# A change to a kernel

A Trainium2 kernel in raw Bass. Each change is traced through the code before it is run; then its result is given, and at the end why.

## The inputs

From the reference program:

~~~python
D_MODEL = 1024
BATCH = 1
SEQ = 512
DEPTH = 1
CHUNK = 64
EPS = 1e-6
D_MIX = D_MODEL
D_A = D_MIX // 2
A_HEADS = 4
A_HEAD_DIM = D_A // A_HEADS
GMLP_BLOCK = 128
D_B = D_MIX - D_A
B_HEADS = 4
B_KEY_DIM = D_B // B_HEADS
B_VAL_DIM = D_B // B_HEADS
D_BK = B_HEADS * B_KEY_DIM
D_BV = B_HEADS * B_VAL_DIM
D_IN = 2 * D_A + 2 * D_BK + 2 * D_BV
N_GROUPS = 4
EXPERTS_PER_GROUP = 8
N_EXPERTS = N_GROUPS * EXPERTS_PER_GROUP
TOP_K_IN_GROUP = 2
D_EXPERT = D_MODEL // 2
MOE_BLOCK = 256
DEPTH_2 = 2
N_MIXERS = 4
CONV_WIDTH = 3
CONV_DIM = D_MODEL
DIL_WINDOWS = (128, 512, 2048)
DIL_RATES = (1, 4, 16)
DIL_HEADS = 8
DIL_HEAD_DIM = D_MODEL // DIL_HEADS
DIL_DIM = DIL_HEADS * DIL_HEAD_DIM
SWA_HALF = 128
SWA_Q_HEADS = 16
SWA_KV_HEADS = 4
SWA_HEAD_DIM = 64
SWA_DIM = SWA_Q_HEADS * SWA_HEAD_DIM
DIFF_HEADS = 8
DIFF_HEAD_DIM = D_MODEL // (2 * DIFF_HEADS)
DIFF_DIM = DIFF_HEADS * 2 * DIFF_HEAD_DIM
Q_BLOCK = 128
ROPE_THETA = 10000.0
NORM_EPS = 1e-6
SUBLN_EPS = 1e-5
def setup_inputs(seed=0):
    out = dict(first_inputs(seed))
    for name, value in second_inputs(seed + 1).items():
        if name != "x":
            out[name + "_2"] = value
    return out
def setup_inputs(seed=0):
    import zlib
    import numpy as np
    out = dict(_drawn_inputs(seed))
    spreads = {}
    factors = {'gmlp_v_gain': 2.936,
     'hgrn_lower_bounds': 4.022,
     'b_group_router': 6.424,
     'b_expert_router': 3.454,
     'norm_g_2': 5.666,
     'final_g_2': 2.822}
    for name, (base, spread) in spreads.items():
        noise = np.random.default_rng([zlib.crc32(name.encode()), seed]).standard_normal(out[name].shape)
        drawn = base * np.exp(spread * noise) if base else spread * noise
        out[name] = __import__('jax').numpy.asarray(drawn.astype(out[name].dtype))
    for name, factor in factors.items():
        out[name] = (out[name] * factor).astype(out[name].dtype)
    return out
~~~

## The kernel

This version passes the check below. Parts that the changes do not touch are left out, as marked.

~~~python
from contextlib import ExitStack
import numpy as np
import concourse.bass as bass
from concourse import mybir
F32 = mybir.dt.float32
F32R = mybir.dt.float32r
BF = mybir.dt.bfloat16
I32 = mybir.dt.int32
ALU = mybir.AluOpType
ACT = mybir.ActivationFunctionType
AX = mybir.AxisListType
D = 1024
NE = 32
CAP = 64
NOV = 12
NBLK = 2 * NE + NOV
NSLOT = NBLK * CAP
RING = 4
EPS = 1e-6
P_IN, P_OUT, P_MOE, P_C0, P_CO, P_DIL, P_DO, N_PANELS = 0, 6, 8, 104, 112, 114, 130, 132
# ... lines 21 to 33 stand in the diff
cc tt0 xr cv y zc tm
sw ra rb qk z vc vt vk scr att fl pt av
# ... lines 36 to 38 left out
def cno(i, n):
    return 4 * i + n if i < P_MOE else 33 + 4 * (i - P_C0) + n
C_WR = 32
def done(c):
    return c + 1 if c < C_WR else c
def program(nc, A, out):
    ctx = ExitStack()
    with ctx:
        def sb(name, shape, dt=F32):
            return ctx.enter_context(nc.sbuf_tensor(name, shape, dt))
        S = {n: ctx.enter_context(nc.semaphore("s_" + n)) for n in SEMS}
        s_rows = [ctx.enter_context(nc.semaphore(f"s_rows{p}")) for p in range(4)]
        s_un = [ctx.enter_context(nc.semaphore(f"s_un{p}")) for p in range(4)]
        s_slot = [ctx.enter_context(nc.semaphore(f"s_slot{j}")) for j in range(9)]
        s_yg = [ctx.enter_context(nc.semaphore(f"s_yg{m}")) for m in range(8)]
        ring = sb("ring", [128, RING, 4096])
        hres = sb("hres", [128, 4, D])
        cols = sb("cols", [128, N_COLS])
        ident = sb("ident", [128, 128])
        ones = sb("ones", [128, 128])
        sm = sb("sm", [128, 64])
        gate = sb("gate", [128, 2, D])
        mcol = sb("mcol", [128, 2, 2, 8])
        AR = 16896
# ... lines 63 to 69 stand in the diff
                ("NH", [128, 8, 512]), ("NL", [128, 8, 512]), ("WH", [128, 2, 1024]), ("WL", [128, 2, 1024]))]
        op_a = operands("a_")
        top.close()
        spare = top.enter_context(nc.sbuf_tensor("spare", [128, 3, 4096], F32))
        top.close()
# ... lines 75 to 81 stand in the diff
            v = ar[:, off:off + n]
            if len(shape) == 2:
                v = v.rearrange("p (a b) -> p a b", a=shape[0])
            if len(shape) == 3:
                v = v.rearrange("p (a b c) -> p a b c", a=shape[0], b=shape[1])
            return v
# ... lines 88 to 91 left out
        def bc(a, *shape):
            return a.to_broadcast(list(shape))
        def last(a):
            return a.rearrange("p (a o) -> p a o", o=1)
        def mid(a):
            return a.rearrange("p (o a) -> p o a", o=1)
        slots = [ring[:, j, :] for j in range(RING)] + [area(4096, 4096), area(0, 4096)] + [spare[:, j, :] for j in range(3)]
        place, former, landing = {}, {}, {}
        def settle(i, s):
# ... lines 101 to 110 stand in the diff
        for i in range(P_C0, N_PANELS):
            settle(i, free_ring[(i - P_C0) % RING])
# ... lines 113 to 129 left out
        gz = gate[:, :, :].rearrange("p a b -> p (a b)")
        vg = area(16384, 512)
        scm = V_[:, 3, :]
        dec = sm[:, 32:64]
        lb, oml = sm[:, 8:12], sm[:, 12:16]
        mx, e0, e1 = sm[:, 16:20], sm[:, 20:24], sm[:, 24:28]
# ... lines 136 to 142 stand in the diff
        def small(*shape):
            v = area(o_r[0], *shape)
# ... lines 145 to 173 stand in the diff
        xg, xT, sg, hh = three(0, 1024), three(1024, 8, 64), three(1536, 256), three(1792, 256)
        hT, ysb = three(2048, 2, 128), three(2304, 512)
        x0c = area(10248, 4, D)
        yg = [area(1024 * j, 1024) for j in range(8)]
# ... lines 178 to 196 left out
        U_IN, U_RT, U_PK, U_DL, U_END = 0, 5, 10, 22, 27
# ... lines 198 to 200 left out
        def tile_done(i, j):
            if i in FEAT or j == 3:
                return S["wdone"], done(cno(i, j))
            return S["tok"], 3 * TOKENS.index(i) + j + 1
        def tensor_program(pe):
            def mm(o, l, m, start, stop):
                return pe.matmul(o, l, m, start=start, stop=stop, skip_group_check=True)
# ... lines 208 to 215 left out
            def lead_panel(i, ops, nb, banks):
                NH, NL, WH, WL = ops
                for k in range(8):
                    pe.wait_ge(S["nh"], nb + k + 1)
                    for j in range(2):
                        c = cno(i, j)
                        h, lo = chunk_dst(WH, c, True), chunk_dst(WL, c, True)
# ... lines 223 to 234 left out
            def feature_tiles(i, ops, banks, js, bank_free):
                NH, NL, WH, WL = ops
                for j in js:
                    c = cno(i, j)
                    h, lo = chunk_dst(WH, c, True), chunk_dst(WL, c, True)
# ... lines 240 to 251 left out
            def token_panel(i, ops, b, nb=None):
                NH, NL, WH, WL = ops
                for n, ch in enumerate(ORDER.get(i, (0, 1, 2, 3))):
                    c = cno(i, n)
                    h, lo = chunk_dst(WH, c, False), chunk_dst(WL, c, False)
# ... lines 257 to 371 left out
                t.then_inc(S["gm_pe"], 1)
# ... lines 373 to 387 stand in the diff
            pe.wait_ge(S["hi"], C_WR + 1)
            pe.wait_ge(S["lo"], C_WR + 1)
            for k in range(8):
# ... lines 391 to 393 left out
                mm(ps[:, 3, :], h_[:, k, :], NL[:, k, :], False, False)
                t = mm(ps[:, 3, :], lo_[:, k, :], NH[:, k, :], False, k == 7)
            t.then_inc(S["rt_pe"], 1)
            pe.wait_ge(S["lt"], 1)
# ... lines 398 to 405 stand in the diff
                o = ps[:, 5, j * 32:(j + 1) * 32]
                mm(o, trib, Mb[:, j, :], True, j == 0)
                for q in range(j):
                    mm(o, oneb, Mb[:, q, :], False, q == j - 1)
# ... lines 410 to 419 stand in the diff
                    t = pe.transpose(ps[:, b, k * 64:(k + 1) * 64], xg[s][0:64, k * 128:(k + 1) * 128],
# ... lines 421 to 437 left out
            n_over, second = read_ctl(pe)
# ... lines 439 to 461 left out
                    pe.sem_inc(S["o_tx"], 1)
# ... lines 463 to 531 left out
            pe.wait_ge(S["cv"], 8)
# ... lines 533 to 542 stand in the diff
            def scores(h, p):
# ... lines 544 to 590 left out
            for h in range(8):
# ... lines 592 to 595 left out
                def behind(j, h=h):
                    proj_free(8 * h + 4 + j - 2)
# ... lines 598 to 630 left out
        def scalar_program(act):
            def hi(i, n):
                c = C_WR if n is None else cno(i, n)
                feat = n is None or i in FEAT
                if c in (33, 34):
                    act.wait_ge(S["m_d2"], NE)
                    act.wait_ge(S["o_d2"], NE)
                elif c >= 2:
                    act.wait_ge(S["wdone"], done(c - 2))
                if n is None:
                    act.wait_ge(S["rt_w"], 16)
                elif n == 0:
                    act.wait_ge(s_slot[place[i]], landing[i])
                buf = (op_a if c <= C_WR else op_b)[2]
                act.activation(chunk_dst(buf, c, feat), chunk_src(i, n), ACT.Copy).then_inc(S["hi"], 1)
# ... lines 646 to 650 left out
            def unit(x, ub, ready):
                def squares(p):
                    ready(p)
                    act.activation(x[:, p, :], hres[:, p, :], ACT.Square,
                                   accum_out=rs[:, p:p + 1]).then_inc(s_un[p], 1)
                def root(p):
                    act.wait_ge(s_un[p], ub + 2)
                    act.activation(rs[:, p:p + 1], rs[:, p:p + 1], ACT.Sqrt).then_inc(s_un[p], 1)
                def scaled(p):
                    act.wait_ge(s_un[p], ub + 4)
                    act.activation(x[:, p, :], hres[:, p, :], ACT.Copy, scale=rs[:, p:p + 1]).then_inc(s_un[p], 1)
                squares(0)
                root(0)
                root(1)
                scaled(0)
                squares(2)
                root(2)
                root(3)
                scaled(2)
# ... lines 670 to 676 left out
            def turned_shift(ops, l, natural, tb, nb, tmps):
                def shifted(k):
# ... lines 679 to 684 left out
                    act.activation(o, src, ACT.Identity, scale=mcol[:, l, 0, k:k + 1],
                                   bias=mcol[:, l, 1, k:k + 1]).then_inc(S["tta"], 1)
# ... lines 687 to 703 left out
            act.dma_start(vg, row(R_VG, 512)).then_inc(S["vgain"], 16)
            act.wait_ge(S["lb"], 3)
            act.activation(sm[:, 20:28], sm[:, 20:28], ACT.Exp).then_inc(S["lb"], 1)
            for j in range(4):
                if j < 2:
                    hi(0, j + 2)
# ... lines 710 to 716 stand in the diff
            for h in range(4):
# ... lines 718 to 723 left out
            hi(2, 1)
            hi(2, 2)
            exps(T_, "t", 0)
# ... lines 727 to 733 stand in the diff
            hi(3, 1)
            exps(B_, "kd", 0)
            hi(3, 2)
            hi(3, 3)
# ... lines 738 to 759 left out
            def squares(name, a, p):
                act.activation(sq[:, p, :], a[:, p, :], ACT.Square).then_inc(S[name], 1)
# ... lines 762 to 782 left out
            act.wait_ge(S["wdone"], done(cno(5, 3)))
            for m, k in enumerate((4, 5, 6, 7, 0, 1, 2, 3)):
                act.wait_ge(S["gm_pe"], 4 + m + 1)
# ... lines 786 to 799 stand in the diff
            act.activation(GL, GL, ACT.Exp).then_inc(S["rt_act"], 1)
            act.wait_ge(S["gexp"], 2)
            act.activation(ex, t1_, ACT.Exp).then_inc(S["rt_act"], 1)
# ... lines 803 to 809 left out
            n_over, second = read_ctl(act)
            act.wait_ge(S["tab"], 1)
            act.wait_ge(S["xn"], 16)
            for n in range(NE):
# ... lines 814 to 823 left out
                with act.Else():
                    if n:
                        act.wait_ge(S["o_sg"], n)
                    act.sem_inc(S["o_sg"], 1)
                act.wait_ge(S["m_d1"], n + 1)
                if n >= 2:
                    act.wait_ge(S["m_d2"], n - 1)
# ... lines 831 to 837 stand in the diff
                    if n:
                        act.wait_ge(S["o_d2"], n)
# ... lines 840 to 846 stand in the diff
                        act.wait_ge(S["o_ht"], n)
                        act.wait_ge(S["o_y"], n)
                    act.sem_inc(S["o_ht"], 1)
                    act.sem_inc(S["o_y"], 1)
            for j in range(NOV):
                with act.If(n_over > j):
                    act.wait_ge(S["o_up"], NE + j + 1)
                    silu_gate(2, 1).then_inc(S["o_sg"], 1)
# ... lines 855 to 863 stand in the diff
            act.activation(sm[0:1, 60:61], ones[0:1, 0:1], ACT.Sqrt)
            def pk_root(p, a, n):
                act.wait_ge(s_un[p], U_PK + n)
                act.activation(a[:, p:p + 1], a[:, p:p + 1], ACT.Sqrt).then_inc(s_un[p], 1)
            def pk_squares(p, a, n):
                act.wait_ge(s_un[p], U_PK + n)
                act.activation(x0c[:, p, :], hres[:, p, :], ACT.Square, accum_out=a[:, p:p + 1]).then_inc(s_un[p], 1)
# ... lines 871 to 938 left out
            def rope(h, i, j, r):
# ... lines 940 to 1007 left out
        def vector_program(dve):
# ... lines 1009 to 1015 left out
            def next_lo(i, n):
                if n < 3:
                    lo(i, n + 1)
                elif i + 1 not in (P_MOE, N_PANELS):
                    lo(i + 1, 0)
            def mean_square(p, a, ub):
                dve.wait_ge(s_un[p], ub + 1)
                dve.tensor_scalar(a[:, p:p + 1], a[:, p:p + 1], 1.0 / D, EPS, ALU.mult, ALU.add).then_inc(s_un[p], 1)
            def inverse(p, a, ub):
                dve.wait_ge(s_un[p], ub + 3)
                dve.reciprocal(a[:, p:p + 1], a[:, p:p + 1]).then_inc(s_un[p], 1)
            def squares(p, x):
                dve.tensor_tensor_reduce(out=x[:, p, :], in0=hres[:, p, :], in1=hres[:, p, :], scale=1.0, scalar=0.0,
                                         op0=ALU.mult, op1=ALU.add, accum_out=rs[:, p:p + 1]).then_inc(s_un[p], 1)
            def unit(x, ub, ready):
                def scaled(p):
                    dve.wait_ge(s_un[p], ub + 4)
                    dve.tensor_scalar(x[:, p, :], hres[:, p, :], rs[:, p:p + 1], None, ALU.mult).then_inc(s_un[p], 1)
                mean_square(0, rs, ub)
                inverse(0, rs, ub)
                ready(1)
                squares(1, x)
                mean_square(1, rs, ub)
                inverse(1, rs, ub)
                mean_square(2, rs, ub)
                inverse(2, rs, ub)
                scaled(1)
                ready(3)
                squares(3, x)
                mean_square(3, rs, ub)
                inverse(3, rs, ub)
                scaled(3)
# ... lines 1048 to 1142 left out
            for h in range(4):
                dve.wait_ge(S["qe"], h + 1)
# ... lines 1145 to 1167 stand in the diff
                    for a in range(2):
# ... lines 1169 to 1178 left out
            dve.wait_ge(S["kt_pe"], 4)
# ... lines 1180 to 1190 stand in the diff
                return a.rearrange("p (a o) -> p a o", o=1).to_broadcast([128, 16, 128])
            def head_sums(name, a):
                dve.wait_ge(S[name], 4)
                dve.tensor_reduce(a, by_head(sq), AX.X, ALU.add).then_inc(S[name], 1)
# ... lines 1195 to 1223 left out
            for m, k in enumerate((4, 5, 6, 7, 0, 1, 2, 3)):
                gain = 1.0 if k < 4 else cols[:, C_OG + k - 4:C_OG + k - 3]
                dve.wait_ge(S["nh"], N_MIX + m + 1)
                dve.scalar_tensor_tensor(out=op_a[1][:, k, :].rearrange("d (p i) -> d i p", p=4),
# ... lines 1228 to 1233 stand in the diff
                                  ALU.add).then_inc(S["mpd"], 1)
                dve.tensor_tensor(mcol[:, l, 0, :], ps[:, 0, 8:16], cols[:, C_BM + 16 * l + 8:C_BM + 16 * l + 16],
                                  ALU.add).then_inc(S["mpd"], 1)
                dve.wait_ge(S["mpd"], 5 * l + 2)
                dve.scalar_tensor_tensor(out=mcol[:, l, 0, :], in0=mcol[:, l, 0, :], scalar=1.0,
                                         in1=cols[:, C_NG + 8 * l:C_NG + 8 * l + 8], op0=ALU.add,
                                         op1=ALU.mult).then_inc(S["mpd"], 1)
                dve.wait_ge(S["bias"], 16 * l + 16)
                for c in range(2):
# ... lines 1243 to 1280 stand in the diff
            def behind():
                if at["sem"]:
                    dve.wait_ge(S[at["sem"]], at["n"][at["sem"]])
            def signals(t, sem="rx"):
                t.then_inc(S[sem], 1)
                at["n"][sem] += 1
                at["sem"] = sem
            dve.wait_ge(S["rt_pe"], 1)
            signals(dve.tensor_scalar(lt[0:36, :], ps[0:36, 3, :], cols[0:36, C_RB:C_RB + 1], None, ALU.add), "lt")
# ... lines 1290 to 1310 left out
            signals(dve.tensor_tensor(GL, GL, bc(last(gm), 128, 4, 4), ALU.subtract), "gexp")
# ... lines 1312 to 1323 left out
            signals(dve.tensor_tensor(Mb, OO[:, 0:4, :], OO[:, 4:8, :], ALU.add), "mb")
# ... lines 1325 to 1367 left out
            behind()
            signals(dve.tensor_scalar(blk_f.bitcast(I32), slot_i, 6, None, ALU.arith_shift_right))
            behind()
            signals(dve.tensor_copy(gs8, blk_f.bitcast(I32)))
# ... lines 1372 to 1387 stand in the diff
            behind()
            signals(dve.reciprocal(t1_, t1_))
            behind()
# ... lines 1391 to 1402 stand in the diff
            dve.wait_ge(S["m_tx"], 1)
# ... lines 1404 to 1539 left out
                        dve.tensor_tensor(h, q, h, ALU.add).then_inc(S["hres"], 1)
# ... lines 1541 to 1547 left out
            def rope(h, i, j, r):
# ... lines 1549 to 1558 left out
            def softmax(h, p):
                a, x, k, tl = 4 * h + p, Sb[p % 2], st[p % 2], p * 128
                m0 = mask[:, (3 - p) * 128:(3 - p) * 128 + 512]
# ... lines 1562 to 1616 left out
            for p in range(4):
                dve.wait_ge(s_un[p], U_END + 4)
                dve.scalar_tensor_tensor(out=res[:, p, :], in0=hres[:, p, :], scalar=rs[:, p:p + 1], in1=fg2,
                                         op0=ALU.mult, op1=ALU.mult).then_inc(s_un[p], 1)
        def gpsimd_program(pool):
            pool.memset(ones[:, :], 1.0).then_inc(S["const"], 1)
            pool.memset(ident[:, :], 0.0).then_inc(S["const"], 1)
# ... lines 1624 to 1635 stand in the diff
                pool.affine_select(out=v, in_=v, compare_op=ALU.is_ge, fill=0.0, base=0, pattern=[[0, 4], [1, 128]],
                                   channel_multiplier=-1).then_inc(S["gm"], 1)
                pool.wait_ge(S["gm"], h + 1)
# ... lines 1639 to 1653 stand in the diff
                pool.wait_ge(s_un[p], U_RT + 5)
            pool.iota(ii[:, 0:32], pattern=[[-1, 32]], base=32, channel_multiplier=0).then_inc(S["pc"], 1)
            pool.wait_ge(S["pc"], 1)
            pool.tensor_copy(rev, ii[:, 0:32]).then_inc(S["pc"], 1)
            pool.wait_ge(S["pc"], 2)
            pool.iota(ii[:, 32:32 + NBLK], pattern=[[1, NBLK]], base=0, channel_multiplier=0).then_inc(S["pc"], 1)
            pool.wait_ge(S["pc"], 3)
            pool.tensor_copy(i_n, ii[:, 32:32 + NBLK]).then_inc(S["pc"], 1)
            pool.tensor_scalar(e64, ii[:, 32:64], 64.0, None, ALU.mult).then_inc(S["pc"], 1)
# ... lines 1663 to 1671 stand in the diff
            pool.affine_select(out=trib, in_=trib, compare_op=ALU.is_gt, fill=0.0, base=0, pattern=[[1, 128]],
                               channel_multiplier=-1).then_inc(S["pc"], 1)
# ... lines 1674 to 1702 stand in the diff
                        pool.wait_ge(S["o_tx"], NE)
# ... lines 1704 to 1726 stand in the diff
                sp.dma_start(hres[:, p, :], x_v[:, p, :]).then_inc(s_rows[p], 16)
            def load(i):
                q = former[i]
                if q is not None:
                    if q < P_MOE or q >= P_C0:
                        sp.wait_ge(S["lo"], cno(q, 3) + 1)
                    else:
                        n, m = (q - P_MOE) // 3, (q - P_MOE) % 3
# ... lines 1735 to 1772 stand in the diff
                    if i < P_C0:
# ... lines 1774 to 1795 stand in the diff
                            bass.ds(e0_ + k, 1), :, :].rearrange("o p c -> p o c"))
# ... lines 1797 to 1801 left out
                    expert(0, 0).then_inc(S["v_w0"], 16)
# ... lines 1803 to 1817 stand in the diff
                load(i)
            for p in range(4):
                sp.wait_ge(S["hres"], 16)
            sp.dma_start(gate[:, 0, :], A["rope"]).then_inc(S["rope"], 16)
            sp.dma_start(mask, A["mask"]).then_inc(S["rope"], 16)
# ... lines 1823 to 1839 left out
def lay_out(x, w):
# ... lines 1841 to 1866 left out
    cols = np.concatenate([
# ... lines 1868 to 1890 left out
def kernel(**inputs):
# ... lines 1892 to 1897 left out
    for name in _INS:
        arrays[f"in_{name}_dram"] = m[name]
        args[name] = nc.dram_tensor(f"in_{name}_dram", m[name].shape, mybir.dt.from_np(m[name].dtype),
                                    kind="ExternalInput").ap()
# ... lines 1902 to 1905 left out
~~~

## The check

Each version is built for the chip and then run in the instruction-level simulator with its race detector on. The run must end, and the outputs must be finite and agree with the reference within bounds. A version can fail by a data race, a semaphore race, a deadlock, NaN or inf, wrong values, a read of memory that it has not written, or a refusal by the build. The simulator fills memory that was never written with NaN and refuses most reads of bytes that still belong to an earlier tile. The race detector takes semaphore waits and drains, with what follows from them, as order. Queue order serves between TensorE's matmuls and transposes, except in the row-tile case below; on another engine it does not order a compute instruction's write after an earlier compute instruction's read, whatever the distance. It also counts as data races, when nothing orders them, two engines on one PSUM bank and 32-partition quadrant, reads included; two matmuls from different row tiles of one tiling mode into one bank and quadrant; and two Pool instructions in which different Q7 cores both read or both write the same 16 partitions, the cores being counted from each operand's start partition. A wait on an engine's compute instruction covers its earlier compute instructions. Most reads of SBUF or PSUM bytes last written under another tensor's name are refused, padding included.

## Change 1, to the kernel above

~~~diff
--- before.py
+++ after.py
@@ -21,13 +21,13 @@
 C_G1, C_G2, C_LB, C_BS, C_CK, C_NG, C_BM, C_C, C_OG, C_RB, C_PW, N_COLS = 0, 8, 16, 24, 28, 52, 68, 100, 108, 112, 113, 145
 R_VG, R_FG, R_FG2, R_BG, N_ROWS = 0, 512, 1536, 2560, 4608
 SEMS = """
-const gm yzero cols ws wsm vgain bias rt_w fgain rope xn
+const gm xz cols ws wsm vgain bias rt_w fgain rope xn
 hi lo wdone tok turn nh nl tta ttd
 lb q fsig f lf k scm b t e qe ke kd dec qb g i
 kt_pe kt sc_pe sce scm_po st sta ot obe vvt uev hv ho gm_pe ga
 cs md hres mp mpd
-rt_pe rt_act lt mb jb ctl ovx wts12 tab gexp pc rx
-wm0 wm1 wm2 wm3 wn0 wn1
+rt_pe rt_act lt mb jb ctl wts12 tab gexp pc rx
+wm0 wm1 wm2
 g0 g1 m_tx m_xt m_up m_sg m_hh m_d1 m_ht m_d2 m_y y0 y1
 o_g o_tx o_xt o_up o_sg o_hh o_d1 o_ht o_d2 o_y oy
 v_w0 v_w1
@@ -63,7 +63,7 @@
         ar = sb("ar", [128, AR])
         wsT = sb("wsT", [128, 4, 128])
         cs = sb("cs", [128, 8])
-        rt = sb("rt", [128, 112])
+        rt = sb("rt", [128, 184])
         top = ExitStack()
         def operands(name):
             return [top.enter_context(nc.sbuf_tensor(name + n, shape, F32R)) for n, shape in (
@@ -75,7 +75,7 @@
         op_b = operands("b_")
         ps = ctx.enter_context(nc.psum_tensor("ps", [128, 8, 512], F32))
         xn_d = nc.dram_tensor("xn_scratch", [512, D], F32, kind="Internal").ap()
-        y_d = nc.dram_tensor("y_scratch", [NSLOT, D], F32, kind="Internal").ap()
+        y_d = nc.dram_tensor("y_scratch", [2048, 512], F32, kind="Internal").ap()
         def area(off, *shape):
             n = int(np.prod(shape))
             assert off + n <= AR, (off, shape)
@@ -101,10 +101,10 @@
             former[i] = max((p for p in place if place[p] == s), default=None)
             place[i] = s
             landing[i] = 16 * sum(1 for p in place if place[p] == s)
-        for i, j in enumerate((0, 1, 2, 3, 0, 1, 0, 1)):
-            settle(i, j)
-        for i, j in enumerate((2, 4, 0, 1, 5, 6, 7, 8, 3)):
-            settle(P_MOE + i, j)
+        for i in range(P_MOE + 4):
+            settle(i, i % 4)
+        for i in range(P_MOE + 4, P_MOE + 9):
+            settle(i, i - P_MOE)
         for i in range(P_MOE + 9, P_C0):
             settle(i, place[i - 9])
         free_ring = [place[p] for p in range(P_C0 - 9, P_C0) if place[p] < RING]
@@ -136,7 +136,7 @@
         rv, ro = sm[:, 16:32], sm[:, 0:16]
         rs, rs2 = sm[:, 0:4], sm[:, 4:8]
         xs = area(0, 4, D)
-        acc0, mb0 = ring[:, 3, 0:3072], [ring[:, 2, 1024 * j:1024 * j + 1024] for j in range(4)]
+        acc0, mb0 = area(13824, 3072), [area(9216 + 1536 * j, 1536) for j in range(3)]
         acc1, mb1 = area(10248, 3072), [area(13320, 1024), area(14344, 1024)]
         stg = area(8192, 8, 128)
         o_r = [8192]
@@ -145,29 +145,27 @@
             o_r[0] += int(np.prod(shape))
             return v
         lt, GL, EL = small(512), small(4, 4), small(4, 32)
-        rev, e64, thr = small(32), small(32), small(8)
+        rev, e64, ji, thr = small(32), small(32), small(16), small(8)
         gs8 = small(8)
         iot, i_n, blk_f, lo_f, sl_f = small(32 + NBLK), small(NBLK), small(8), small(8), small(8)
-        Jm, Bm = small(8, 64), small(8, NBLK)
+        Jm, Bm, slot = small(8, 128), small(8, NBLK), small(128)
         sc1, EM, POS, CNT = small(4, 32), small(4, 32), small(4, 32), small(32)
         OO = small(8, 32)
         X = small(8, 32)
-        gm, gs, g4 = small(4), small(4), small(4, 4)
-        m1, m2, gp, t1_, ex = [sm[:, 32 + 4 * j:36 + 4 * j] for j in range(5)]
+        gm, gs, m1, m2, g4 = small(4), small(4), small(4), small(4), small(4, 4)
         sec, flg = small(32), small(2)
-        nov, ovo, c7 = small(32), small(32), small(32, 7)
-        pc, sc_, vc = small(8), small(8), small(8)
-        w_flat = wsT[:, :, :].rearrange("p a b -> p (a b)")
-        oc, incl, ji = w_flat[:, 0:384].rearrange("p (a b) -> p a b", a=NOV), w_flat[:, 384:416], w_flat[:, 416:432]
+        nov, incl, ovo, c7 = small(32), small(32), small(32), small(32, 7)
+        pc, sc_, vc, oc = small(8), small(8), small(8), small(16, 32)
         Mb = small(64).bitcast(BF).rearrange("p (a b) -> p a b", a=4)
         trib, oneb = small(64).bitcast(BF), small(64).bitcast(BF)
-        ogt = small(4, 4)
+        ogt, gp, t1_, ex = small(4, 4), small(4), small(4), small(4)
         ii = iot.bitcast(I32)
         w12 = rt[:, 0:8]
         slot_i = rt[:, 8:16].bitcast(I32)
         tab_i = rt[:, 16:16 + NBLK].bitcast(I32)
         ctl = rt[:, 92:108].bitcast(I32)
-        tokid = rt[:, 108:112]
+        row_i = rt[:, 108:108 + NBLK].bitcast(I32)
+        tokid, half, empty = small(8), small(1), small(NBLK)
         ov = [area(0, 4096), area(4096, 4096)]
         def three(off, *shape):
             return [area(8192 + 2816 * j + off, *shape) for j in range(3)]
@@ -373,15 +371,18 @@
             pe.wait_ge(S["nl"], N_MIX + 4)
             token_panel(6, op_a, 0, N_MIX)
             token_panel(7, op_a, 4)
-            def mod_columns(acc):
+            def mod_end(acc):
                 for j in range(16):
                     mm(ps[:, 0, j:j + 1], acc[:, j * 128:(j + 1) * 128], ones[:, 0:1], True, True)
                 mm(ps[:, 0, 16:17], ones[:, :], ones[:, 0:1], True, True).then_inc(S["mp"], 1)
-            def mod_gate(acc):
                 for c in range(2):
                     mm(ps[:, 1 + c, :], ones[:, :], acc[:, 2048 + 512 * c:2560 + 512 * c], True,
                        True).then_inc(S["mp"], 1)
+            pe.wait_ge(S["hres"], 3)
+            pe.wait_ge(S["md"], 16)
+            mod_end(acc0)
             pe.wait_ge(S["hres"], 8)
+            pe.wait_ge(S["mpd"], 5)
             turn(xs, U_RT + 5, banks_of(T_RT))
             NH, NL, WH, WL = op_a
             h_, lo_ = chunk_dst(WH, C_WR, True), chunk_dst(WL, C_WR, True)
@@ -398,8 +399,6 @@
             for p in range(4):
                 t = pe.transpose(ps[:, 4, p * 36:p * 36 + 36], lt[0:36, p * 128:(p + 1) * 128], ident[0:36, 0:36])
             t.then_inc(S["rt_pe"], 1)
-            pe.wait_ge(S["md"], 24)
-            mod_columns(acc0)
             pe.wait_ge(S["pc"], 12)
             pe.wait_ge(S["mb"], 1)
             for j in range(4):
@@ -410,10 +409,9 @@
             for j in range(4):
                 t = mm(ps[:, 5, 128:160], oneb, Mb[:, j, :], j == 0, j == 3)
             t.then_inc(S["rt_pe"], 1)
-            mod_gate(acc0)
             for c in range(8):
                 pe.wait_ge(S["jb"], c + 2)
-                t = mm(ps[0:CAP, 6, 0:NBLK], Jm[:, c, :], Bm[:, c, :], c == 0, c == 7)
+                t = mm(ps[:, 6, 0:NBLK], Jm[:, c, :], Bm[:, c, :], c == 0, c == 7)
             t.then_inc(S["rt_pe"], 1)
             def turn_x(s, b):
                 for k in range(8):
@@ -533,10 +531,9 @@
             token_panel(P_CO, op_b, 0, N_CO)
             pe.wait_ge(S["zc"], 8)
             token_panel(P_CO + 1, op_b, 4)
-            pe.wait_ge(S["md"], 24 + 24)
+            pe.wait_ge(S["md"], 16 + 24)
             pe.wait_ge(S["tm"], 3)
-            mod_columns(acc1)
-            mod_gate(acc1)
+            mod_end(acc1)
             pe.wait_ge(S["tm"], 8)
             pe.wait_ge(S["mpd"], 10)
             turn(x0d, U_DL + 5, banks_of(T_DL))
@@ -710,7 +707,6 @@
                 if j == 3:
                     hi(1, 0)
                 evict(0, j, QB[:, j, :], ACT.Silu, "q", j)
-            act.activation(cs[:, :], cols[:, C_C:C_C + 8], ACT.Silu).then_inc(S["cs"], 1)
             for j in range(4):
                 next_hi(1, j)
                 evict(1, j, K_[:, j, :], ACT.Sigmoid, "fsig", 4 + j)
@@ -727,7 +723,6 @@
             hi(2, 3)
             exps(T_, "qe", 0, -1.0)
             hi(3, 0)
-            act.wait_ge(S["yzero"], 16 * 11)
             for t in range(4):
                 evict(2, t, G9[:, t, :], ACT.Silu, "g", t)
             exps(T_, "t", 4)
@@ -786,14 +781,15 @@
                 gain = 1.0 if k < 4 else cols[:, C_OG + k - 4:C_OG + k - 3]
                 act.activation(op_a[0][:, k, :].rearrange("d (p i) -> d i p", p=4),
                                ps[:, m, :].rearrange("d (i p) -> d i p", p=4), ACT.Copy, scale=gain).then_inc(S["nh"], 1)
+            act.activation(cs[:, :], cols[:, C_C:C_C + 8], ACT.Silu).then_inc(S["cs"], 1)
             for i in (6, 7):
                 for n in range(4):
                     next_hi(i, n)
-            hi(C_WR, None)
             unit(xs, U_RT, lambda p: act.wait_ge(S["hres"], 5 + p))
             for p in range(4):
                 act.wait_ge(s_un[p], U_RT + 5)
             act.dma_start(xn_d.rearrange("(p i) d -> i p d", p=4), xs).then_inc(S["xn"], 16)
+            hi(C_WR, None)
             act.wait_ge(S["wdone"], done(cno(7, 3)))
             turned(op_a, cols[:, C_G2:C_G2 + 8], False, T_RT)
             act.wait_ge(S["gexp"], 1)
@@ -831,7 +827,7 @@
                 copy_h(s, 4).then_inc(S["m_ht"], 1)
                 act.wait_ge(S["m_d2"], n + 1)
                 if n >= 2:
-                    act.wait_ge(S[f"y{s}"], 32 * (n // 2))
+                    act.wait_ge(S[f"y{s}"], 16 * (n // 2))
                 copy_y(s, 5).then_inc(S["m_y"], 1)
                 with act.If(second(n)):
                     act.wait_ge(S["o_d1"], n + 1)
@@ -840,7 +836,7 @@
                     copy_h(2, 6).then_inc(S["o_ht"], 1)
                     act.wait_ge(S["o_d2"], n + 1)
                     if n:
-                        act.wait_ge(S["oy"], 32 * n)
+                        act.wait_ge(S["oy"], 16 * n)
                     copy_y(2, 7).then_inc(S["o_y"], 1)
                 with act.Else():
                     if n:
@@ -855,9 +851,9 @@
                     act.wait_ge(S["o_d1"], NE + j + 1)
                     copy_h(2, 2).then_inc(S["o_ht"], 1)
                     act.wait_ge(S["o_d2"], NE + j + 1)
-                    act.wait_ge(S["oy"], 32 * NE)
+                    act.wait_ge(S["oy"], 16 * NE)
                     if j:
-                        act.wait_ge(S["oy"], 32 * (NE + j))
+                        act.wait_ge(S["oy"], 16 * (NE + j))
                     copy_y(2, 3).then_inc(S["o_y"], 1)
             hi(P_C0, 0)
             hi(P_C0, 1)
@@ -1145,23 +1141,6 @@
                 dve.tensor_tensor(QB[:, h, :], QB[:, h, :], E_[:, h, :], ALU.mult).then_inc(S["qb"], 1)
             lo(3, 3)
             lo(4, 0)
-            def modulate(l, acc, bufs, parts, step):
-                wd = 3072 // parts
-                k, q, s = step // parts, step % parts, step % len(bufs)
-                o, m0 = acc[:, q * wd:(q + 1) * wd], 24 * l
-                dve.wait_ge(S[f"{('wm', 'wn')[l]}{s}"], 16 * (step // len(bufs) + 1))
-                if k == 0:
-                    t = dve.tensor_scalar(o, bufs[s], cs[:, 0:1], None, ALU.mult)
-                else:
-                    dve.wait_ge(S["md"], m0 + step - parts + 1)
-                    t = dve.scalar_tensor_tensor(out=o, in0=bufs[s], scalar=cs[:, k:k + 1], in1=o, op0=ALU.mult,
-                                                 op1=ALU.add)
-                t.then_inc(S["md"], 1)
-            def modulate0(steps):
-                for step in steps:
-                    modulate(0, acc0, mb0, 3, step)
-            dve.wait_ge(S["cs"], 1)
-            modulate0(range(0, 6))
             def states(hp, banks, sb_):
                 for n in range(7):
                     dve.wait_ge(S["st"], sb_ + n + 1)
@@ -1180,11 +1159,8 @@
             states(0, range(7), 0)
             for n in range(4):
                 next_lo(4, n)
-                modulate0(range(6 + 3 * n, 9 + 3 * n))
-            modulate0(range(18, 20))
             dve.wait_ge(S["ot"], 2)
             states(2, (6, 7, 0, 1, 2, 3, 4), 7)
-            modulate0(range(20, 24))
             def by_head(a):
                 return a.rearrange("p t (g c) -> p (t g) c", g=4)
             def wide(a):
@@ -1228,6 +1204,18 @@
                                          in0=ps[:, m, :].rearrange("d (i p) -> d i p", p=4), scalar=gain,
                                          in1=f32(op_a[0][:, k, :].rearrange("d (p i) -> d i p", p=4)), op0=ALU.mult,
                                          op1=ALU.subtract).then_inc(S["nl"], 1)
+            def modulate(l, acc, bufs, parts, step):
+                wd = 3072 // parts
+                k, q, s = step // parts, step % parts, step % len(bufs)
+                o, m0 = acc[:, q * wd:(q + 1) * wd], 16 * l
+                dve.wait_ge(S[f"wm{s}"], 16 * (step // len(bufs) + 1) + 16 * ((6, 5)[s] if l else 0))
+                if k == 0:
+                    t = dve.tensor_scalar(o, bufs[s], cs[:, 0:1], None, ALU.mult)
+                else:
+                    dve.wait_ge(S["md"], m0 + step - parts + 1)
+                    t = dve.scalar_tensor_tensor(out=o, in0=bufs[s], scalar=cs[:, k:k + 1], in1=o, op0=ALU.mult,
+                                                 op1=ALU.add)
+                t.then_inc(S["md"], 1)
             def mod_end(l):
                 dve.wait_ge(S["mp"], 3 * l + 1)
                 dve.tensor_tensor(mcol[:, l, 1, :], ps[:, 0, 0:8], cols[:, C_BM + 16 * l:C_BM + 16 * l + 8],
@@ -1243,38 +1231,20 @@
                     dve.wait_ge(S["mp"], 3 * l + 2 + c)
                     g = gate[:, l, 512 * c:512 * c + 512]
                     dve.tensor_tensor(g, ps[:, 1 + c, :], g, ALU.add).then_inc(S["mpd"], 1)
-            def residual(c, j):
-                h = hres[:, j, c * 512:c * 512 + 512]
-                dve.wait_ge(*tile_done(6 + c, j))
-                dve.tensor_tensor(h, ps[:, 4 * c + j, :], h, ALU.add).then_inc(S["hres"], 1)
+            dve.wait_ge(S["cs"], 1)
             dve.wait_ge(S["gm_pe"], 12)
-            for n in range(4):
-                next_lo(6, n)
-            for j in range(4):
-                residual(0, j)
-            for n in range(4):
-                next_lo(7, n)
-            def scaled(p):
-                dve.wait_ge(s_un[p], U_RT + 4)
-                dve.tensor_scalar(xs[:, p, :], hres[:, p, :], rs[:, p:p + 1], None, ALU.mult).then_inc(s_un[p], 1)
-            residual(1, 0)
-            residual(1, 1)
-            mean_square(0, rs, U_RT)
-            dve.wait_ge(S["hres"], 6)
-            squares(1, xs)
-            inverse(0, rs, U_RT)
-            residual(1, 2)
-            mean_square(1, rs, U_RT)
-            residual(1, 3)
-            inverse(1, rs, U_RT)
-            scaled(1)
-            dve.wait_ge(S["hres"], 8)
-            squares(3, xs)
-            mean_square(2, rs, U_RT)
-            mean_square(3, rs, U_RT)
-            inverse(2, rs, U_RT)
-            inverse(3, rs, U_RT)
-            scaled(3)
+            for i in (6, 7):
+                for n in range(4):
+                    next_lo(i, n)
+                    if n == 3:
+                        for j in range(4):
+                            h = hres[:, j, (i - 6) * 512:(i - 6) * 512 + 512]
+                            dve.wait_ge(*tile_done(i, j))
+                            dve.tensor_tensor(h, ps[:, 4 * (i - 6) + j, :], h, ALU.add).then_inc(S["hres"], 1)
+                    for m in range(2):
+                        modulate(0, acc0, mb0, 2, 8 * (i - 6) + 2 * n + m)
+            unit(xs, U_RT, lambda p: dve.wait_ge(S["hres"], 5 + p))
+            mod_end(0)
             lo(C_WR, None)
             turned(op_a, cols[:, C_G2:C_G2 + 8], False, T_RT, N_RT)
             at = {"sem": None, "n": dict.fromkeys(SEMS, 0)}
@@ -1372,16 +1342,24 @@
             behind()
             signals(dve.scalar_tensor_tensor(out=lo_f, in0=gs8, scalar=float(-CAP), in1=sl_f, op0=ALU.mult, op1=ALU.add))
             behind()
-            signals(dve.tensor_tensor(Jm, bc(last(lo_f), 128, 8, CAP), bc(mid(i_n[:, 0:CAP]), 128, 8, CAP),
+            dve.wait_ge(S["xz"], 4)
+            signals(dve.tensor_tensor(Jm, bc(last(lo_f), 128, 8, 128), bc(mid(slot), 128, 8, 128),
                                       ALU.is_equal), "jb")
             for c in range(8):
-                signals(dve.tensor_scalar(Bm[:, c, :], i_n, gs8[:, c:c + 1], tokid[:, c % 4:c % 4 + 1], ALU.is_equal,
+                signals(dve.tensor_scalar(Bm[:, c, :], i_n, gs8[:, c:c + 1], tokid[:, c:c + 1], ALU.is_equal,
                                           ALU.mult), "jb")
+            signals(dve.tensor_tensor(oc, bc(mid(incl), 128, 16, 32), bc(last(ji), 128, 16, 32), ALU.is_le))
+            behind()
+            signals(dve.tensor_reduce(ji, oc, AX.X, ALU.add))
+            behind()
+            signals(dve.tensor_scalar(ji, ji, float(NE - 1), 3.0, ALU.min, ALU.mult))
+            behind()
+            signals(dve.tensor_scalar(ctl[:, 1:1 + NOV], ji[:, 0:NOV], float(P_MOE), None, ALU.add))
+            behind()
             signals(dve.tensor_copy(ctl[:, 13:15], flg))
+            behind()
             signals(dve.tensor_copy(ctl[:, 0:1], incl[:, 31:32]), "ctl")
-            dve.wait_ge(S["rt_pe"], 4)
-            signals(dve.tensor_copy(tab_i[0:CAP, :], ps[0:CAP, 6, 0:NBLK]), "tab")
-            mod_end(0)
+            behind()
             signals(dve.tensor_tensor(t1_, m2, m1, ALU.subtract), "gexp")
             dve.wait_ge(S["rt_act"], 2)
             signals(dve.tensor_scalar(t1_, ex, 1.0, None, ALU.add))
@@ -1391,12 +1369,20 @@
             signals(dve.tensor_tensor(w12[:, 0:4], gp, t1_, ALU.mult))
             behind()
             signals(dve.tensor_tensor(w12[:, 4:8], w12[:, 0:4], ex, ALU.mult), "wts12")
+            dve.wait_ge(S["rt_pe"], 4)
+            signals(dve.tensor_scalar(empty, ps[:, 6, 0:NBLK], 0.0, 8192.0, ALU.is_equal, ALU.mult))
+            behind()
+            signals(dve.scalar_tensor_tensor(out=row_i, in0=ps[:, 6, 0:NBLK], scalar=half, in1=empty, op0=ALU.add,
+                                             op1=ALU.add))
+            behind()
+            signals(dve.tensor_scalar(tab_i, row_i, 1, 4607, ALU.arith_shift_right, ALU.bitwise_and))
+            behind()
+            signals(dve.tensor_scalar(tab_i[0:CAP, 0:2], tab_i[0:CAP, 0:2], 511, None, ALU.bitwise_and), "tab")
             def scale_x(s, b):
                 return dve.tensor_tensor(xT[s], ps[:, b, :].rearrange("p (k j) -> p k j", k=8),
                                          bc(last(cols[:, C_G2:C_G2 + 8]), 128, 8, 64), ALU.mult)
             def gated(s, b):
                 return dve.tensor_tensor(hh[s], sg[s], ps[:, b, 256:512], ALU.mult)
-            dve.wait_ge(S["ctl"], 1)
             n_over, second = read_ctl(dve)
             dve.wait_ge(S["tab"], 1)
             dve.wait_ge(S["xn"], 16)
@@ -1624,12 +1610,6 @@
             pool.wait_ge(S["const"], 2)
             pool.affine_select(out=ident[:, :], in_=ident[:, :], compare_op=ALU.not_equal, fill=1.0, base=0,
                                pattern=[[-1, 128]], channel_multiplier=1).then_inc(S["const"], 1)
-            pool.memset(gz, 0.0).then_inc(S["const"], 1)
-            pool.wait_ge(S["const"], 4)
-            pool.wait_ge(s_slot[3], 16)
-            yz = y_d[NE * CAP:NSLOT, :].rearrange("(p r) d -> p (r d)", p=128)
-            for c in range(11):
-                pool.dma_start(yz[:, c * 2048:(c + 1) * 2048], gz).then_inc(S["yzero"], 16)
             for h in range(4):
                 v = SC[:, h, :].rearrange("s (p c) -> s p c", p=4)
                 pool.wait_ge(S["sce"], h + 1)
@@ -1639,15 +1619,20 @@
                 pool.memset(v[0:64, :, 64:128], 0.0).then_inc(S["scm_po"], 1)
             pool.wait_ge(S["ws"], 16)
             pool.memset(wsT[64:128, :, 0:64], 0.0).then_inc(S["wsm"], 1)
-            def load_mod1(step):
-                k, q, s = step // 3, step % 3, step % 2
-                if step >= 2:
-                    pool.wait_ge(S["md"], 24 + step - 1)
-                pool.dma_start(mb1[s], A["wmod"][8 + k, :, q * 1024:(q + 1) * 1024]).then_inc(S[f"wn{s}"], 16)
+            def load_mod(l, bufs, parts, step):
+                wd = 3072 // parts
+                k, q, s = step // parts, step % parts, step % len(bufs)
+                if step >= len(bufs):
+                    pool.wait_ge(S["md"], 16 * l + step - len(bufs) + 1)
+                pool.dma_start(bufs[s], A["wmod"][8 * l + k, :, q * wd:(q + 1) * wd]).then_inc(S[f"wm{s}"], 16)
             pool.wait_ge(S["gm_pe"], 12)
             pool.wait_ge(S["ho"], 10)
+            for step in range(3):
+                load_mod(0, mb0, 2, step)
             pool.dma_start(gate[:, 0, :], row(R_BG, 1024)).then_inc(S["bias"], 16)
             pool.dma_start(stg, A["wr"]).then_inc(S["rt_w"], 16)
+            for step in range(3, 16):
+                load_mod(0, mb0, 2, step)
             pool.wait_ge(S["hi"], C_WR + 1)
             pool.wait_ge(S["lo"], C_WR + 1)
             for p in range(4):
@@ -1663,9 +1648,15 @@
             pool.tensor_copy(ji, ii[:, 32:48]).then_inc(S["pc"], 1)
             pool.wait_ge(S["pc"], 5)
             pool.tensor_copy(thr[:, 0:8], e64[:, 1:9]).then_inc(S["pc"], 1)
-            pool.iota(ii[:, 0:4], pattern=[[128, 4]], base=0, channel_multiplier=1).then_inc(S["pc"], 1)
+            pool.iota(ii[:, 0:8], pattern=[[1024, 2], [256, 4]], base=2, channel_multiplier=2).then_inc(S["pc"], 1)
             pool.wait_ge(S["pc"], 8)
-            pool.tensor_copy(tokid, ii[:, 0:4]).then_inc(S["pc"], 1)
+            pool.tensor_copy(tokid, ii[:, 0:8]).then_inc(S["pc"], 1)
+            pool.tensor_copy(slot[:, 0:64], i_n[:, 0:64]).then_inc(S["xz"], 1)
+            pool.tensor_copy(slot[:, 64:128], i_n[:, 0:64]).then_inc(S["xz"], 1)
+            pool.memset(half, -1.0).then_inc(S["xz"], 1)
+            pool.wait_ge(S["xz"], 3)
+            pool.memset(half[0:64, :], -2.0).then_inc(S["xz"], 1)
+            pool.wait_ge(S["xz"], 4)
             pool.memset(oneb, 1.0).then_inc(S["pc"], 1)
             pool.memset(trib, 1.0).then_inc(S["pc"], 1)
             pool.wait_ge(S["pc"], 11)
@@ -1674,29 +1665,43 @@
             def gather(s, n):
                 return pool.indirect_dma_start(
                     out=xg[s][0:64, :], out_offset=None, in_=xn_d,
-                    in_offset=bass.IndirectOffsetOnAxis(ap=tab_i[0:64, n:n + 1], axis=0))
+                    in_offset=bass.IndirectOffsetOnAxis(ap=tab_i[0:64, n:n + 1], axis=0),
+                    bounds_check=511, oob_is_err=False)
+            def scatter(s, n):
+                return pool.indirect_dma_start(
+                    out=y_d, out_offset=bass.IndirectOffsetOnAxis(ap=row_i[:, n:n + 1], axis=0),
+                    in_=ysb[s], in_offset=None, bounds_check=2047, oob_is_err=False)
             pool.wait_ge(S["ctl"], 1)
             n_over, second = read_ctl(pool)
             pool.wait_ge(S["tab"], 1)
             pool.wait_ge(S["xn"], 16)
             for n in range(2):
                 gather(n, n).then_inc(S[f"g{n}"], 16)
+            pool.memset(xg[2][0:64, :], 0.0).then_inc(S["xz"], 1)
+            pool.wait_ge(S["xz"], 5)
             for n in range(NE + 1):
                 if n:
                     if n + 1 < NE:
                         pool.wait_ge(S["m_tx"], n)
                         gather((n + 1) % 2, n + 1).then_inc(S[f"g{(n + 1) % 2}"], 16)
                 if n < NE:
-                    with pool.If(second(n)):
-                        if n:
-                            pool.wait_ge(S["o_g"], 16 * n)
-                            pool.wait_ge(S["o_tx"], n)
-                        gather(2, NE + n).then_inc(S["o_g"], 16)
+                    if n:
+                        pool.wait_ge(S["o_g"], 16 * n)
+                        pool.wait_ge(S["o_tx"], n)
+                    gather(2, NE + n).then_inc(S["o_g"], 16)
+                if n:
+                    m = n - 1
+                    pool.wait_ge(S["m_y"], m + 1)
+                    scatter(m % 2, m).then_inc(S[f"y{m % 2}"], 16)
+                    pool.wait_ge(S["o_y"], m + 1)
+                    with pool.If(second(m)):
+                        if m:
+                            pool.wait_ge(S["oy"], 16 * m)
+                        scatter(2, NE + m).then_inc(S["oy"], 16)
                     with pool.Else():
-                        if n:
-                            pool.wait_ge(S["o_g"], 16 * n)
-                            pool.wait_ge(S["o_tx"], n)
-                        pool.dma_start(xg[2][0:16, 0:16], xn_d[0:16, 0:16]).then_inc(S["o_g"], 16)
+                        if m:
+                            pool.wait_ge(S["oy"], 16 * m)
+                        pool.dma_start(rt[0:16, 8:16], xn_d[0:16, 0:8]).then_inc(S["oy"], 16)
             for j in range(NOV):
                 with pool.If(n_over > j):
                     if j == 0:
@@ -1704,23 +1709,22 @@
                     else:
                         pool.wait_ge(S["o_tx"], NE + j)
                     gather(2, 2 * NE + j).then_inc(S["o_g"], 16)
-                    pool.wait_ge(S["oy"], 32 * (NE + j + 1))
+                    pool.wait_ge(S["o_y"], NE + j + 1)
+                    pool.wait_ge(S["oy"], 16 * (NE + j))
+                    scatter(2, 2 * NE + j).then_inc(S["oy"], 16)
+                    pool.wait_ge(S["oy"], 16 * (NE + j + 1))
             pool.wait_ge(S["m_d2"], NE)
             pool.wait_ge(S["m_y"], NE)
-            pool.wait_ge(S["y0"], 32 * (NE // 2))
-            pool.wait_ge(S["y1"], 32 * (NE // 2))
-            pool.wait_ge(S["oy"], 32 * NE)
-            pool.wait_ge(S["yzero"], 16 * 11)
+            pool.wait_ge(S["y0"], 16 * (NE // 2))
+            pool.wait_ge(S["y1"], 16 * (NE // 2))
+            pool.wait_ge(S["oy"], 16 * NE)
+            y_v = y_d.rearrange("(c p i h) d -> c p i (h d)", c=2, p=4, i=128)
             for m in range(8):
-                p, c = m // 2, m % 2
-                pool.indirect_dma_start(
-                    out=yg[m], out_offset=None, in_=y_d,
-                    in_offset=bass.IndirectOffsetOnAxis(ap=slot_i[:, 4 * c + p:4 * c + p + 1], axis=0)
-                ).then_inc(s_yg[m], 16)
+                pool.dma_start(yg[m], y_v[m % 2, m // 2]).then_inc(s_yg[m], 16)
             pool.dma_start(gate[:, 1, :], row(R_BG + 1024, 1024)).then_inc(S["bias"], 16)
             pool.wait_ge(S["nl"], N_CV + 8)
             for step in range(24):
-                load_mod1(step)
+                load_mod(1, mb1, 3, step)
         def sync_program(sp):
             x_v = A["x"].rearrange("o (i p) d -> (o i) p d", p=4)
             for p in range(4):
@@ -1735,38 +1739,23 @@
                         sp.wait_ge(S["m_d2" if m == 2 else "m_up"], n + 1)
                         sp.wait_ge(S["o_d2" if m == 2 else "o_up"], n + 1)
                 sp.dma_start(slots[place[i]], A["wts"][i, :, :]).then_inc(s_slot[place[i]], 16)
-            for i in range(6):
+            for i in range(P_MOE):
                 load(i)
-            sp.wait_ge(S["lo"], cno(2, 3) + 1)
-            for step in range(24):
-                k, q, j = step // 3, step % 3, step % 4
-                if step >= 4:
-                    sp.wait_ge(S["md"], step - 4 + 1)
-                sp.dma_start(mb0[j], A["wmod"][k, :, q * 1024:(q + 1) * 1024]).then_inc(S[f"wm{j}"], 16)
-            load(6)
-            sp.wait_ge(S["md"], 24)
-            load(P_MOE)
-            load(7)
             sp.wait_ge(S["gm_pe"], 12)
             sp.wait_ge(S["ho"], 10)
-            for i in range(P_MOE + 1, P_MOE + 4):
+            sp.wait_ge(S["wm0"], 16 * 6)
+            for i in range(P_MOE, P_MOE + 5):
                 load(i)
             sp.wait_ge(S["xn"], 16)
             sp.wait_ge(S["turn"], 16)
-            load(P_MOE + 4)
+            load(P_MOE + 5)
             sp.wait_ge(S["rt_pe"], 1)
-            for i in range(P_MOE + 5, P_MOE + 8):
-                load(i)
+            load(P_MOE + 6)
+            load(P_MOE + 7)
             sp.wait_ge(S["ctl"], 1)
             n_over, second = read_ctl(sp)
-            sp.wait_ge(S["mp"], 3)
             sp.wait_ge(S["g0"], 16)
             load(P_MOE + 8)
-            def store(n, s):
-                for hf in range(2):
-                    t = sp.dma_start(y_d[n * CAP:(n + 1) * CAP, hf * 512:(hf + 1) * 512],
-                                     ysb[s][64 * hf:64 * hf + 64, :])
-                    yield t
             for n in range(NE):
                 for m in range(3):
                     i = P_MOE + 3 * n + m + 9
@@ -1774,22 +1763,8 @@
                         load(i)
                     if P_MOE + 3 * n + m == former[P_C0]:
                         load(P_C0)
-                sp.wait_ge(S["m_y"], n + 1)
-                for t in store(n, n % 2):
-                    t.then_inc(S[f"y{n % 2}"], 16)
-                with sp.If(second(n)):
-                    sp.wait_ge(S["o_y"], n + 1)
-                    if n:
-                        sp.wait_ge(S["oy"], 32 * n)
-                    for t in store(NE + n, 2):
-                        t.then_inc(S["oy"], 16)
-                with sp.Else():
-                    if n:
-                        sp.wait_ge(S["oy"], 32 * n)
-                    sp.sem_inc(S["oy"], 32)
             for j in range(NOV):
                 with sp.If(n_over > j):
-                    sp.wait_ge(S["ovx"], 1)
                     e0_ = sp.value_load(ctl[0:1, 1 + j:2 + j], min_val=P_MOE, max_val=P_MOE + 3 * NE - 3)
                     def expert(s, k, e0_=e0_):
                         return sp.dma_start(ov[s].rearrange("p (o c) -> p o c", o=1), A["wts"][
@@ -1803,15 +1778,12 @@
                     expert(1, 1).then_inc(S["v_w1"], 16)
                     sp.wait_ge(S["o_up"], NE + j + 1)
                     expert(0, 2).then_inc(S["v_w0"], 16)
-                    sp.wait_ge(S["o_y"], NE + j + 1)
-                    for t in store(2 * NE + j, 2):
-                        t.then_inc(S["oy"], 16)
             sp.wait_ge(S["m_d2"], NE)
             sp.wait_ge(S["m_y"], NE)
             sp.wait_ge(S["m_hh"], NE)
-            sp.wait_ge(S["y0"], 32 * (NE // 2))
-            sp.wait_ge(S["y1"], 32 * (NE // 2))
-            sp.wait_ge(S["oy"], 32 * NE)
+            sp.wait_ge(S["y0"], 16 * (NE // 2))
+            sp.wait_ge(S["y1"], 16 * (NE // 2))
+            sp.wait_ge(S["oy"], 16 * NE)
             sp.dma_start(fgr, row(R_FG, 1024)).then_inc(S["fgain"], 16)
             sp.wait_ge(s_yg[7], 16)
             for i in range(P_C0 + 1, P_DIL + 4):
~~~

### Trace

1. Hunks in order.
 - SEMS: drops yzero, ovx, wm3, wn0, wn1 and adds xz.
 - `rt` grows from 112 to 184 columns. `y_d` becomes [2048, 512].
 - Slot placement: panels 0 to 11 use slots i%4, panels 12 to 16 use slots 4 to 8.
 - `acc0`/`mb0` move from the ring into `ar`. The `small` list changes. `row_i`, `half`, `empty`, `slot` and an 8-column `tokid` appear.
 - PE: one `mod_end` before the router turn; the table matmul takes M = 128.
 - ACT: `cs` moves later, the yzero wait goes, and y counts go from 32 to 16.
 - DVE: modulation moves behind gm_pe, `unit` replaces the inline code, and the ctl, row and tab arithmetic is new.
 - Pool: zero fill gone, `load_mod` for both layers, scatters, unconditional o_g gathers.
 - SP: stores and modulation loads gone, load order changed.

2. Space in `area`. Running sums of `small`: 656 after EL, 744 after thr, 752 gs8, 960 sl_f, 2720 slot (1024+608+128), 3136 CNT, 3648 X, 3680 g4, 3714 flg, 4034 c7, 4570 oc, 4762 oneb, 4790 ex, 4875 empty. The end is 8192 + 4875 = 13067, below AR = 16896. `row_i` ends at 108 + 76 = 184, exactly the width of rt. `mb0` covers 9216 to 13824 and `acc0` 13824 to 16896, so both fit.

3. Do the small tiles race with mb0, which shares their bytes? Pool writes them only after `pool.wait_ge(S["lo"], C_WR + 1)`. DVE issues `lo(C_WR, None)` after `mod_end(0)`, which waits mp 1, 2 and 3, so PE has read acc0 by then. The lt write comes later still. Closed. stg spans 8192 to 9216 and does not touch mb0. Earlier tenants of 9216 onward are mostly in left-out lines; the mb0 loads follow `gm_pe` 12 and `ho` 10, and DVE writes acc0 after `gm_pe` 12.

4. Modulation counts, layer 0: 16 steps, wd = 1536, three buffers. Step 0 waits wm0 ≥ 16, step 3 waits wm0 ≥ 32, step 15 waits wm0 ≥ 96. Pool issues step 3 after md ≥ 1 and step 15 after md ≥ 13, so each buffer has one transfer in flight. Totals are 6, 5 and 5. Layer 1 adds 16·(6,5)[s] and m0 = 16; step 0 waits wm0 ≥ 112, which is the seventh load. PE waits 16 and 16 + 24. DVE steps `8*(i-6)+2n+m` run 0 to 15. SP's wait wm0 ≥ 96 needs only md progress, which needs panels 6 and 7, and `range(P_MOE)` loads those first. No cycle.

5. PSUM in the early `mod_end(acc0)`: banks 0, 1 and 2. `hres` ≥ 3 means DVE has evicted banks 0 to 2 of panel 6; bank 3 is untouched. DVE reads them after mp and raises mpd 5 times (2+1+2), and PE waits `mpd` 5 before turning into those banks. Closed. DVE's `unit` precedes its mod_end and waits only on ACT and hres, with ACT's `squares(0)` waiting hres 5. The s_un handshake is the usual ub+1 to ub+5.

6. Slots. Panels 8 to 11 go to 0 to 3 and panel 12 to slot 4 (area 4096), all after gm_pe and ho. Panel 13 goes to slot 5 (area 0, over xs) after `xn` and `turn` 16. Panels 14 and 15 lie over NH and NL, and are loaded after rt_pe 1. Panel 16 lies over WH/WL, loaded later still. The last nine panels have slots 6,7,8,0,1,2,3,4,5, so free_ring = [0,1,2,3] and former[P_C0] = 98, n = 30, m = 0. The SP loop reaches it and `load` waits m_up ≥ 31. Closed.

7. Row numbers. iota gives 2 + 2i + 1024c + 256p, at most 2048. `slot` repeats 0..63, so partitions j and j+64 of bank 6 hold the same value. With half = -2 or -1, rows are 1024c+256p+2i+h, which matches `"(c p i h) d -> c p i (h d)"`. Full columns are exact in fp32.

8. Do empty slots go wrong? Value 0 gives 8192 − 2 = 8190, or 8191 above partition 63. Both exceed bounds_check 2047, so the scatter drops them. tab: 8190 >> 1 = 4095, and 4095 & 4607 = 511, an in-bounds row; the gather reads a real token and the result is discarded. For c = 1, (512+128p+i) & 4607 drops bit 9, giving 128p+i. No NaN enters xg. Every token/choice/half has a row, so y_d is fully written if overflow blocks are served.

9. New Pool writes: the slot copies read i_n after `pc` 8. `half` is memset to −1, xz 3 is waited, then the lower half gets −2 and xz reaches 4. DVE waits xz 4 before Jm, hence before using half. The `oc`/`ji` chain has `behind()` between dependent operations. `read_ctl(dve)` no longer has its explicit ctl wait, but a `behind()` stands right after the ctl signal and waits on ctl. Closed.

10. Does the first gather into xg overwrite live small tiles? `tab` is the last DVE signal and follows wts12; DVE has waited rt_pe 4 and rt_act 2. PE, ACT and Pool are finished with them. The xg[2] memset starts at 13824, above 13067, and acc0 there is dead. gather(2, NE) follows xz 5.

11. Expert loop on Pool. Trip 0: gather(2,32). Trip 1: gather 2 after m_tx 1, gather(2,33) after o_g 16 and o_tx 1, then scatter 0 after m_y 1, then o_y 1. Trip 16: gather 17, then scatter 15. Trip 32: only scatter 31 and its second. ACT overwrites ysb[s] for n after y{s} ≥ 16(n//2), which is block n−2 landed. For n = 1 second, oy ≥ 16 comes from trip 1, which needs m_y 1 and o_y 1. Totals are 16·16 for y0 and y1 and 16·32 for oy. The PE lookahead lines are left out.

12. The Else DMA writes rt[0:16, 8:16], which is slot_i. DVE's last use of slot_i precedes tab, and w12 is at 0:8. Each such DMA waits oy 16m, so they are ordered. In the overflow path, `oy` 16(NE+j) precedes the scatter, and ctl[1:13] is written before `ctl` signals. min(ji,31)·3+8 stays at or below 101, inside max_val.

13. Scatters m−1 and m may be in flight together on y_d. The Trainium skill says DMAs are unordered, but their in-range rows are disjoint because each row names one token, choice and half; out-of-range rows write nothing. The final `y_v` loads wait y0, y1 and oy in full.

14. Removed names. The yzero, wm3 and wn waits vanish with their increments. For `ovx` the wait in SP is gone, but no printed line ever increments it; a left-out line using it would no longer resolve. The deciding DVE lines are left out, so this stays a risk and not a finding.

15. Legality: the table matmul outputs 76 columns in one bank. DVE reads one PSUM operand per instruction; the row and tab operations write int32 in SBUF. Shift and mask run on int32. Pool touches no PSUM.

16. Weighing: no certain fault was met. The riskiest new access is the token-row scatter into y_d with later reads; it closes by `pool.wait_ge(S["oy"], 16 * NE)`, the two y waits and the disjoint row numbering. Remaining doubt lies in left-out uses of `ovx` and in how the detector treats overlapping indirect scatters. The forecast is a pass.

Verdict before the run: it passes the check (chance of passing: 72 in 100).

### Result

The version passed the check.

## Why change 1 passed

A near version failed with a data race:

~~~text
RaceCondition: Serialization hazard (Pool instruction with Q7 core 4 writing SBUF partitions 64-79 then Pool instruction with Q7 core 0 writing SBUF partitions 64-79): the earlier instruction is Pool instruction #46 and engine Pool is only synchronized with Pool instructions through #43 when the current instruction issues; two Q7 cores both reading, or both writing, the same 16 SBUF partitions at the same time can corrupt data and hang the Pool engine (seen on trn2 hardware). Make the Pool engine wait for the earlier instruction's completion before it issues the current one.
Earlier instruction:
[cut]
~~~

From that version to this one:

~~~diff
--- before.py
+++ after.py
@@ -1654,6 +1654,8 @@
             pool.tensor_copy(slot[:, 0:64], i_n[:, 0:64]).then_inc(S["xz"], 1)
             pool.tensor_copy(slot[:, 64:128], i_n[:, 0:64]).then_inc(S["xz"], 1)
+            pool.memset(half, -1.0).then_inc(S["xz"], 1)
+            pool.wait_ge(S["xz"], 3)
             pool.memset(half[0:64, :], -2.0).then_inc(S["xz"], 1)
-            pool.memset(half[64:128, :], -1.0).then_inc(S["xz"], 1)
+            pool.wait_ge(S["xz"], 4)
             pool.memset(oneb, 1.0).then_inc(S["pc"], 1)
             pool.memset(trib, 1.0).then_inc(S["pc"], 1)
~~~

The place most easily broken is the Pool block that fills `slot` and `half`. The deciding rule comes from the message and the settled core count: cores are counted from the operand's start partition, and two cores writing the same 16 partitions need a wait. The Trainium skill adds that consecutive Pool instructions are no barrier between cores.

In the near version, `pool.memset(half[64:128, :], -1.0)` starts at 64, so core 0 writes partitions 64-79. A full-height write such as `pool.tensor_copy(slot[:, 64:128], i_n[:, 0:64])` starts at 0 and gives those partitions to core 4. No wait stands between them; the message says Pool is synchronized only through #43 while the earlier write is #46. That #46 is this second `slot` copy is likely; the pair is cut from the message.

Here `pool.memset(half, -1.0)` starts at 0, so every partition keeps its core. The following `pool.memset(half[0:64, :], -2.0)` also starts at 0, with cores 0 to 3 on partitions 0-63. The two memsets overlap in bytes, and `pool.wait_ge(S["xz"], 3)` orders them: two copies and the full memset make 3. The half memset makes 4, the count DVE awaits. Removing only that wait was not run.

On a chip. No chip run of this version is shown, and a pass in the simulator leaves that open.

The trace in hindsight. The forecast was right. Step 9 came nearest: it followed `half` through −1, the xz 3 wait, −2 and xz 4, which closes the overlapping write and the DVE read. It never looked at start partitions or Q7 cores, so the hazard shown by the near version was left unexamined, and step 16 named the scatter as riskiest instead. The area total 13067, the wm0 counts 96 and 112, the row limit 2048 and the table bound 101 all recount. Step 14 rested on left-out lines; the pass settles that `ovx` has no use that breaks the build, and that the detector accepts the scatters in flight together.

To carry over. When a change adds Pool compute writes to partial partition ranges, count the Q7 cores from each operand's start partition and look for a completion wait wherever a different core, or an overlapping write, meets the same 16 partitions.
